# A change to a kernel

A Trainium2 kernel in raw Bass. Each change is traced through the code before it is run; then its result is given, and at the end why.

## The inputs

From the reference program:

~~~python
D_MODEL = 1024
BATCH = 1
SEQ = 256
DEPTH = 4
N_MIXERS = 3
EPS = 1e-6
SB_HEAD_DIM = 64
SB_HEADS = D_MODEL // SB_HEAD_DIM
Q_BLOCK = 128
CHUNK = 128
SG_WIDTH = D_MODEL
SG_GROUPS = 8
SG_HEAD_DIM = SG_WIDTH // SG_GROUPS
SSM_GROUP = 16
SSM_GROUPS = D_MODEL // SSM_GROUP
SSM_STATE = 64
DT_MIN = 1e-3
DT_MAX = 1e-1
D_FF = 2816
CONV_K = 3
N_A = (DEPTH + 2) // 3
N_B = (DEPTH + 1) // 3
N_C = DEPTH // 3
DEPTH_2 = 1
GRID_W = 64
CTX_LEN = 256
ROPE_THETA = 10000.0
V_HEAD_DIM = 128
QK_NOPE_DIM = 128
QK_ROPE_DIM = 64
Q_LORA_RANK = 256
KV_LORA_RANK = 256
MLA_HEADS = D_MODEL // (2 * V_HEAD_DIM)
MLA_WIDTH = MLA_HEADS * V_HEAD_DIM
QK_HEAD_DIM = QK_NOPE_DIM + QK_ROPE_DIM
HGRN_KEY_DIM = 128
HGRN_VAL_DIM = 128
HGRN_HEADS = D_MODEL // (2 * HGRN_VAL_DIM)
HGRN_WIDTH = HGRN_HEADS * HGRN_KEY_DIM
CHUNK_2 = 64
MIX_WIDTH = MLA_WIDTH + HGRN_HEADS * HGRN_VAL_DIM
IN_COLS = sum(IN_SIZES)
D_FF_2 = -(-8 * D_MODEL // (3 * 256)) * 256
_drawn_inputs = setup_inputs
def setup_inputs(seed=0):
    out = dict(first_inputs(seed))
    for name, value in second_inputs(seed + 1).items():
        if name != "x":
            out[name + "_2"] = value
    return out
def setup_inputs(seed=0):
    import zlib
    import numpy as np
    out = dict(_drawn_inputs(seed))
    spreads = {}
    factors = {'sg_norm_g': 2.915,
     'ssm_lam_re': 8.0,
     'ssm_log_dt': 2.725,
     'ssm_b_re': 3.581,
     'ssm_b_im': 3.573,
     'ssm_c_re': 3.613,
     'ssm_c_im': 3.474,
     'ffn_conv_b': 4.426,
     'ctx_2': 4.007,
     'g_norm_mix_2': 3.686,
     'g_norm_ffn_2': 3.736,
     'g_q_norm_2': 8.0,
     'w_uq_2': 2.977,
     'g_kv_norm_2': 8.0,
     'lb_fwd_2': 7.446,
     'lb_bwd_2': 8.0,
     'g_hgrn_norm_2': 8.0}
    for name, (base, spread) in spreads.items():
        noise = np.random.default_rng([zlib.crc32(name.encode()), seed]).standard_normal(out[name].shape)
        drawn = base * np.exp(spread * noise) if base else spread * noise
        out[name] = __import__('jax').numpy.asarray(drawn.astype(out[name].dtype))
    for name, factor in factors.items():
        out[name] = (out[name] * factor).astype(out[name].dtype)
    return out
~~~

## The kernel

This version passes the check below. Parts that the changes do not touch are left out, as marked.

~~~python
from contextlib import ExitStack
import numpy as np
import concourse.bass as bass
from concourse import mybir
F32 = mybir.dt.float32
R32 = mybir.dt.float32r
BF16 = mybir.dt.bfloat16
ALU = mybir.AluOpType
ACT = mybir.ActivationFunctionType
AX = mybir.AxisListType
P = 128
T = 256
D = 1024
KT = D // P
EPS = 1e-6
UNIT = 2048
RING = 3
FF = 2816
# ... lines 19 to 33 stand in the diff
def vector_columns():
    at, n = {}, 0
    for name, k in (("norm_g", 4 * 2 * KT), ("final_norm_g", KT), ("sg_norm_g", KT), ("ssm_d", KT),
                    ("conv", 4 * 2 * FT * 4), ("b_mod", 6 * KT), ("g_mix", KT), ("g_ffn", KT),
                    ("g_q", 2), ("g_kv", 2), ("lb_fwd", 8), ("lb_bwd", 8), ("g_on", 1),
                    ("g_final", KT), ("c", 2 * KT), ("eps", 1),
                    ("lam_re", 32), ("lam_im", 32), ("log_dt", 32)):
        at[name] = n
        n += k
    return at, n
VC, NVEC = vector_columns()
# ... lines 45 to 49 left out
IN0 = STARTS[13]
RAW_USED = (IN0 + 4, IN0 + 5)
# ... lines 52 to 66 left out
def program(nc, wst, vec, cst, xin, sgw, sgb, sbc, ctxin, ropes, out):
    with ExitStack() as ctx:
# ... lines 69 to 72 left out
        raw = sb("raw", [P, RING, UNIT])
        whi = sb("whi", [P, RING, UNIT], R32)
        wlo = sb("wlo", [P, RING, UNIT], R32)
# ... lines 76 to 81 left out
        VEC = sb("VEC", [P, NVEC])
# ... lines 83 to 86 left out
        SCV = sb("SCV", [P, 2 * KT])
        MODV = sb("MODV", [P, 6 * KT, 2])
        MODG = sb("MODG", [P, 2, KT, 2])
        SM = sb("SM", [P, 512])
        PS = ctx.enter_context(nc.psum_tensor("PS", [P, 8, 512], F32))
# ... lines 92 to 102 left out
        def vcol(name, i):
            return VEC[:, VC[name] + i:VC[name] + i + 1]
# ... lines 105 to 142 left out
        DEN, DENI = (MODV[:, 16 * i:16 * i + 16, :].rearrange("p a b -> p (a b)") for i in range(2))
        LR = VEC[:, VC["lam_re"]:VC["lam_re"] + 32]
        LI = VEC[:, VC["lam_im"]:VC["lam_im"] + 32]
        DT = VEC[:, VC["log_dt"]:VC["log_dt"] + 32]
# ... lines 147 to 180 left out
        names = ["const_in", "x_in", "sg_in", "s5_in", "w_hi", "w_lo", "w_used", "pp_taken", "sq_ready",
# ... lines 182 to 187 left out
                 "rot_ready", "x5_ready", "jump", "jump_parts", "y5_ready", "y5_sum", "gelu5", "silu_c", "mod_vec",
                 "ctx_in", "mod_gain", "normed", "wide_taken", "csq", "csum", "crms", "crinv", "cnormed",
# ... lines 190 to 194 left out
        S = {n: sem(n) for n in names}
        w_loaded = [sem(f"w_loaded{i}") for i in range(RING)]
        block = ctx.enter_context(nc.Block())
        @block.sync
        def _(sp):
            sp.dma_start(VEC[:, :], vec).then_inc(S["const_in"], 16)
            sp.dma_start(CST[:, :], cst).then_inc(S["const_in"], 16)
            sp.dma_start(XT[:, :, :], xin).then_inc(S["x_in"], 16)
            for u in range(RING):
                sp.dma_start(raw[:, u, :], wst[u]).then_inc(w_loaded[u], 16)
            def load(u0, j, it=None):
# ... lines 206 to 212 stand in the diff
                    if before in RAW_USED:
                        sp.wait_ge(S["w_used"], before + 1)
                src = wst[u] if it is None else wst[bass.ds(u + step, 1)].squeeze(0)
                sp.dma_start(raw[:, u % RING, :], src).then_inc(w_loaded[u % RING], 16)
            def loads(u0, u1):
                n = (u1 - u0) // RING if not any(u0 <= u + RING < u1 for u in RAW_USED) else 0
                if n > 1:
                    with sp.Fori(0, n) as it:
                        for j in range(RING):
                            load(u0, j, it)
# ... lines 223 to 236 stand in the diff
            def split_hi(s, it=None):
                u, r = unit_of(s), s % RING
                step = 0 if it is None else it
                act.wait_ge(w_loaded[u % RING], 16 * (u // RING + 1) + 16 * step)
                if s >= RING:
                    act.wait_ge(S["w_used"], unit_of(s - RING) + 1 + RING * step)
                act.activation(whi[:, r, :], raw[:, u % RING, :], ACT.Copy).then_inc(S["w_hi"], 1)
            def ahead(u):
                while t.s < limit(u) and t.s <= split_index(u) + 2:
                    split_hi(t.s)
                    t.s += 1
            def used(u, step=0):
                act.wait_ge(S["w_used"], u + 1 + step)
# ... lines 250 to 259 left out
            def norm(shift=None, at=0):
                rms()
                for k in range(KT):
# ... lines 263 to 266 left out
                    else:
                        sh = MODV[:, shift[0] + k, shift[1]:shift[1] + 1]
# ... lines 269 to 277 left out
            def residual():
                def ready(mp):
                    ahead(t.u)
# ... lines 281 to 284 left out
            def ffn(layer, conv=True, aside=None, tail=None):
                u0, q0, up0, hid0 = t.u, t.pp, t.up, t.hid
                def up(j, it=None):
                    k = 0 if it is None else it
                    u = u0 + 2 + 3 * (j // 2 - 1) + j % 2 if j >= 2 else u0 + j
                    act.wait_ge(S["w_used"], u + 1 + 3 * k)
                    if conv:
                        for i in range(2):
                            c = VC["conv"] + (layer * FT + j) * 8 + 4 * i
                            w2 = VEC[:, c + 2:c + 3] if it is None else VEC[:, bass.ds(it * 16 + c + 2, 1)]
                            cb = VEC[:, c + 3:c + 4] if it is None else VEC[:, bass.ds(it * 16 + c + 3, 1)]
# ... lines 296 to 303 left out
                def hidden(h, it=None):
                    k = 0 if it is None else it
                    act.wait_ge(S["hid_ready"] if conv else S["pp_taken"], (up0 if conv else q0) + 2 * h + 2 + 2 * k)
                    if h > 0:
                        act.wait_ge(S["w_used"], u0 + 2 + 3 * h + 3 * k)
# ... lines 309 to 311 left out
                for j in range(2):
                    ahead(u0 + j)
# ... lines 314 to 327 left out
                ahead(t.u)
# ... lines 329 to 338 left out
            def attention():
                for n in range(8):
                    ahead(t.u)
# ... lines 342 to 347 left out
                for n in range(4):
                    ahead(t.u)
# ... lines 350 to 376 left out
            def gating():
                for n in range(4):
                    ahead(t.u)
# ... lines 380 to 388 left out
                for n in range(4):
                    ahead(t.u)
# ... lines 391 to 402 left out
            def sines():
                for i, tab in enumerate((TS, TC)):
                    act.wait_ge(S["s5_angle"], i + 1)
                    act.activation(tab, tab, ACT.Sin, scale=6.283185).then_inc(S["s5_table"], 1)
            def state_space():
                for n in range(4):
                    ahead(t.u)
                    used(t.u)
                    if n == 0:
                        act.wait_ge(S["s5_moved"], 1)
                    act.activation(U5[:, 2 * n:2 * n + 2, :],
                                   PS[:, 4 + t.pp % 2, :].rearrange("p (a b) -> p a b", a=2), ACT.Copy)\
# ... lines 415 to 421 stand in the diff
                    act.activation(y, y, ACT.Gelu_apprx_tanh).then_inc(S["gelu5"], 1)
                    act.wait_ge(S["gelu5"], c + 1)
                    act.activation(XH[:, :, 64 * c:64 * c + 64], y, ACT.Copy).then_inc(S["op_hi"], 1)
                t.op += 4
                def ready(mp):
                    for j in (2 * mp, 2 * mp + 1):
                        ahead(t.u)
                        used(t.u)
                        act.activation(SG[:, j % 2, :], PS[:, 4 + t.pp % 2, T:2 * T], ACT.Sigmoid)\
# ... lines 431 to 434 left out
                ahead(t.u)
                squares(ready)
            def last_mixer():
# ... lines 438 to 442 left out
                def step():
                    ahead(t.u)
# ... lines 445 to 448 left out
                for i, (c, n) in enumerate(((CKV, 512), (CQ, T))):
# ... lines 450 to 476 left out
                ahead(t.u)
# ... lines 478 to 493 left out
                for i in range(6):
# ... lines 495 to 505 left out
                    for _ in range(2 if i < 4 else 0):
# ... lines 507 to 527 left out
                for d in range(2):
                    act.wait_ge(S["scan_r"], d + 1)
                    act.activation(W1, W1, ACT.Exp).then_inc(S["exp_r"], 1)
                    act.wait_ge(S["d1_ready"], d + 1)
                    act.activation(QA[d].rearrange("p h t -> p (h t)"), W2, ACT.Exp).then_inc(S["e1_ready"], 1)
                    act.activation(EQ[d].rearrange("p h t -> p (h t)"), W1, ACT.Exp).then_inc(S["e1_ready"], 1)
                    last = 0 if d else CH - 1
                    act.activation(EL[d], W1.rearrange("p (h c t) -> p h c t", h=4, c=4)[:, :, :, last], ACT.Exp)\
                        .then_inc(S["e1_ready"], 1)
# ... lines 537 to 542 stand in the diff
                act.activation(W3, PS[:, 2:4, :].rearrange("p a b -> p (a b)"), ACT.Sqrt, bias=vcol("eps", 0),
                               scale=1.0 / P).then_inc(S["h_rms"], 1)
                act.wait_ge(S["h_y"], 3)
                act.activation(XH[:, 4:8, 0:T], W1.rearrange("p (h t) -> p h t", h=4), ACT.Copy)\
                    .then_inc(S["op_hi"], 1)
                t.op += 2
                residual()
            act.wait_ge(S["const_in"], 32)
            act.activation(SCV[:, :], VEC[:, VC["c"]:VC["c"] + 2 * KT], ACT.Silu).then_inc(S["silu_c"], 1)
            act.activation(DT, DT, ACT.Exp).then_inc(S["s5_dt"], 1)
            ahead(0)
# ... lines 554 to 558 left out
            ffn(0)
# ... lines 560 to 565 left out
            ffn(1, tail=sines)
# ... lines 567 to 569 left out
            ffn(2)
# ... lines 571 to 579 left out
            ffn(3, aside=context)
# ... lines 581 to 584 left out
            ffn(0, conv=False)
            rms()
        @block.vector
        def _(dve):
            t = Tally()
            def split_lo(s, it=None):
                u, r = unit_of(s), s % RING
                step = 0 if it is None else it
                dve.wait_ge(S["w_hi"], s + 1 + RING * step)
                dve.tensor_tensor(wlo[:, r, :], raw[:, u % RING, :], whi[:, r, :].bitcast(F32), ALU.subtract)\
                    .then_inc(S["w_lo"], 1)
            def ahead(u):
                while t.s < limit(u) and t.s <= split_index(u) + 2:
                    split_lo(t.s)
                    t.s += 1
            def used(u):
                dve.wait_ge(S["w_used"], u + 1)
# ... lines 602 to 609 left out
            def norm(g, src=XT, shift=None, at=0):
                rstd()
                for k in range(KT + 1):
# ... lines 613 to 615 left out
                    if k >= 1:
# ... lines 617 to 619 left out
                        else:
                            dve.wait_ge(S["op_hi"], t.op + k)
                            sh = MODV[:, shift[0] + m, shift[1]:shift[1] + 1]
                            dve.scalar_tensor_tensor(XL[:, m, at:at + T], XN[:, m, :], sh,
                                                     XH[:, m, at:at + T].bitcast(F32), ALU.add, ALU.subtract)\
                                .then_inc(S["op_lo"], 1)
                t.op += KT
            def norm_stream(name):
                rstd()
                for k in range(KT):
# ... lines 630 to 635 stand in the diff
                return lambda k: MODG[:, i, k, s:s + 1]
            def residual():
                for mp in range(4):
                    ahead(t.u)
                    used(t.u)
                    x = XT[:, 2 * mp:2 * mp + 2, :]
                    dve.tensor_tensor(x, PS[:, 4 + t.pp % 2, :].rearrange("p (a b) -> p a b", a=2), x, ALU.add)\
                        .then_inc(S["pp_taken"], 1)
                    t.u += 1
                    t.pp += 1
            def ffn(layer, conv=True, aside=None):
                u0, q0, up0, hid0 = t.u, t.pp, t.up, t.hid
                def up(j, it=None):
                    k = 0 if it is None else it
                    bank = PS[:, 4 + (q0 + j) % 2, :].rearrange("p (a b) -> p a b", a=2)
                    if conv:
                        dve.wait_ge(S["conv0"], up0 + j + 1 + 2 * k)
                        for back in (1, 2):
                            for i in range(2):
                                c = VC["conv"] + (layer * FT + j) * 8 + 4 * i + 2 - back
                                w = VEC[:, c:c + 1] if it is None else VEC[:, bass.ds(it * 16 + c, 1)]
                                y = CA[:, j % 2, i, back:T]
                                ins = dve.scalar_tensor_tensor(y, bank[:, i, 0:T - back], w, y, ALU.mult, ALU.add)
# ... lines 659 to 666 left out
                    else:
# ... lines 668 to 670 left out
                        dve.tensor_tensor(HID[:, j % 2, :], bank[:, 0, :], SG[:, j % 2, :], ALU.mult)\
# ... lines 672 to 677 left out
                for j in range(2):
                    ahead(u0 + j)
# ... lines 680 to 693 left out
                ahead(t.u)
                used(t.u)
                for mp in range(4):
                    if conv:
                        x = XT[:, 2 * mp:2 * mp + 2, :]
                        ins = dve.tensor_tensor(x, PS[:, mp, :].rearrange("p (a b) -> p a b", a=2), x, ALU.add)
                    else:
                        for m in (2 * mp, 2 * mp + 1):
                            ins = dve.scalar_tensor_tensor(XT[:, m, :], PS[:, mp, (m % 2) * T:(m % 2 + 1) * T],
                                                           MODV[:, 5 * KT + m, 0:1], XT[:, m, :],
                                                           ALU.mult, ALU.add)
# ... lines 705 to 710 left out
            def attention():
                for n in range(12):
                    ahead(t.u)
# ... lines 714 to 732 left out
            def gating():
                for n in range(4):
                    ahead(t.u)
# ... lines 736 to 741 left out
                for c in range(2):
                    dve.tensor_tensor_reduce(GJ[:, c, :], GV[:, c, :], GV[:, c, :], 1.0, 0.0, ALU.mult, ALU.add,
# ... lines 744 to 750 left out
                for n in range(2):
                    ahead(t.u + n)
                for g in range(8):
                    if g % 2 == 0:
                        dve.wait_ge(S["mix_ready"], g // 2 + 1)
                    dve.scalar_tensor_tensor(
                        GS[:, g, :].rearrange("p (c t) -> p c t", c=2),
                        PS[:, g // 2, (g % 2) * T:(g % 2 + 1) * T].rearrange("p (c t) -> p c t", c=2),
                        vcol("sg_norm_g", g), GB[:, g, :].unsqueeze(1).broadcast_to([P, 2, P]),
                        ALU.mult, ALU.add).then_inc(S["gs_ready"], 1)
                for n in range(4):
                    if n >= 2:
                        ahead(t.u)
# ... lines 764 to 780 left out
            def turned():
                dve.wait_ge(S["s5_turned"], 1)
                dve.wait_ge(S["s5_clear"], 1)
                for i, b in enumerate((BRE, BIM)):
# ... lines 785 to 789 left out
            def state_space():
                for n in range(4):
                    ahead(t.u)
                    if n == 0:
                        dve.wait_ge(S["s5_xb"], 4)
                        dve.tensor_copy(AR64, AER)
                        dve.tensor_copy(AI64, AEI).then_inc(S["s5_moved"], 1)
                        link(dve.memset(SM[:, 64:128], 0.0))
                    if n == 1:
                        turned()
# ... lines 800 to 806 stand in the diff
                    return v.rearrange("p (a b) -> p a b", a=2)
                def products(s):
                    wk, b = W5[s % 3], 2 * (s % 2)
                    tc, ts, _ = tables(s)
                    dve.wait_ge(S["bu_ready"], s + 1)
                    if s >= 3:
                        dve.wait_ge(S["y5_ready"], s - 2)
                    re, im = PS[:, b:b + 2, 0:T], PS[:, b:b + 2, T:2 * T]
                    dve.tensor_tensor(halves(wk[0]), re, halves(tc), ALU.mult)
# ... lines 816 to 818 left out
                def scans(s):
# ... lines 820 to 823 left out
                    if s >= 4:
                        dve.wait_ge(S["jump"], 2 * (s - 3))
                        for v, j in ((wk[0], JRE), (wk[2], JIM)):
                            v0 = v.rearrange("p (a b) -> p a b", b=64)[:, :, 0]
                            ins = dve.tensor_tensor(v0, v0, j[:, c8], ALU.add)
                        link(ins)
                    dve.tensor_tensor_scan(wk[1], mg, wk[0], 0.0, ALU.mult, ALU.add)
                    dve.tensor_tensor_scan(wk[3], mg, wk[2], 0.0, ALU.mult, ALU.add)\
# ... lines 832 to 836 left out
                    if s < 12:
# ... lines 838 to 843 left out
                        dve.tensor_tensor(JIM[:, c8], JC[:, c8], JD[:, c8], ALU.add).then_inc(S["jump"], 1)
                def outputs(c):
                    tok = slice(64 * c, 64 * c + 64)
                    dve.wait_ge(S["y5_ready"], 4 * c + 4)
                    for k in range(KT):
                        ins = dve.scalar_tensor_tensor(U5[:, k, tok], U5[:, k, tok], vcol("ssm_d", k),
                                                       PS[:, 4 + c % 2, 64 * k:64 * k + 64], ALU.mult, ALU.add)
# ... lines 851 to 854 left out
                for st in range(17):
                    if st < 16:
                        products(st)
                    if st >= 1:
                        scans(st - 1)
                    if st >= 6 and st % 4 == 2:
                        outputs(st // 4 - 1)
                    if st >= 7 and st % 4 == 3:
                        lows(st // 4 - 1)
# ... lines 864 to 878 stand in the diff
                    dve.wait_ge(S["glu_sig"], j + 1)
                    dve.tensor_tensor(CA[:, j % 2, 0, :], PS[:, 4 + t.pp % 2, 0:T], SG[:, j % 2, :], ALU.mult)\
                        .then_inc(S["pp_taken"], 1)
                    dve.wait_ge(S["pp_taken"], t.pp + 1)
                    dve.tensor_tensor(XT[:, j, :], XT[:, j, :], CA[:, j % 2, 0, :], ALU.add)\
                        .then_inc(S["glu_mul"], 1)
                    t.u += 1
                    t.pp += 1
            def last_mixer():
                raw_lb = VEC[:, VC["lb_fwd"]:VC["lb_fwd"] + 16].rearrange("p (d h r) -> p d h r", d=2, h=4)
# ... lines 889 to 892 left out
                link(dve.tensor_tensor(LBS, LBD[:, :, :, 0], LBD[:, :, :, 1], ALU.add))
                link(dve.reciprocal(LBS, LBS))
                link(dve.tensor_tensor(LBV, LBD[:, :, :, 0], LBS, ALU.mult))
                link(dve.tensor_scalar(OML, LBV, -1.0, 1.0, ALU.mult, ALU.add))
                for _ in range(2):
                    ahead(t.u)
                    t.u += 1
                for i, (c, r, g) in enumerate(((CKV, RC, "g_kv"), (CQ, RQ, "g_q"))):
                    ahead(t.u)
# ... lines 902 to 908 left out
                ahead(t.u)
                t.u += 1
                ahead(t.u)
                t.u += 1
                cos, sin = RP[0:64, 0, :], RP[0:64, 1, :]
                def b4(v):
                    return v.unsqueeze(1).broadcast_to([64, 4, T])
                for i, (x, rot, cc, ss) in enumerate((
# ... lines 917 to 922 left out
                    dve.tensor_tensor(x, ta, tb, ALU.add).then_inc(S["roped"], 1)
# ... lines 924 to 944 left out
                for i in range(6):
                    ahead(t.u)
                    t.u += 1
                    for _ in range(2 if i < 4 else 1):
                        item(n)
                        n += 1
                for i in range(2):
                    ahead(t.u)
# ... lines 953 to 960 left out
                for d in range(2):
                    dve.wait_ge(S["sig_ready"], d + 1)
                    for h in range(4):
                        g = GK[d][:, :, h, :]
                        ins = dve.tensor_scalar(g, g, OML[:, d, h:h + 1], LBV[:, d, h:h + 1], ALU.mult, ALU.add)
                    ins.then_inc(S["f_ready"], 1)
                for d in range(2):
                    dve.wait_ge(S["lf_ready"], d + 1)
                    link(dve.tensor_scalar(GK[d], GK[d], -1.0, 1.0, ALU.mult, ALU.add))
                    t1 = W1.rearrange("p (h t) -> p h t", h=4)
                    for h in range(4):
                        for half in range(2):
                            lo = P * ((1 - half) if d == 0 else half)
                            first = lo + P - 1 if d == 0 else lo
                            before = first + 1 if d == 0 else first - 1
                            init = t1[:, h, before:before + 1] if half else 0.0
# ... lines 977 to 979 left out
                            link(dve.tensor_tensor_scan(o, ones, g, init, ALU.mult, ALU.add))
# ... lines 981 to 985 left out
                    if d == 0:
                        link(dve.tensor_tensor_scan(W1, M64, g, 0.0, ALU.mult, ALU.add))
                    else:
                        link(dve.tensor_tensor_scan(W1[:, ::-1], M64, g[:, ::-1], 0.0, ALU.mult, ALU.add))
                    b = W1.rearrange("p (c t) -> p c t", t=CH)
                    mid, end = (CH // 2, 0) if d else (CH // 2 - 1, CH - 1)
                    for tt, at in ((W2, mid), (W3, end)):
                        ins = dve.tensor_tensor(tt.rearrange("p (c t) -> p c t", t=CH), b,
                                                b[:, :, at:at + 1].broadcast_to([P, 16, CH]), ALU.subtract)
# ... lines 995 to 1002 left out
                    dve.tensor_tensor(GK[d][:, 0], W3.rearrange("p (h t) -> p h t", h=4), GK[d][:, 0], ALU.mult)\
                        .then_inc(S["qk_ready"], 1)
                    dve.wait_ge(S["qk_ready"], d + 1)
                kwt = W1, W2
                for d in range(2):
                    dve.wait_ge(S["kwt"], d + 1)
                    dve.tensor_copy(kwt[d], PS[:, 4 + 2 * d:6 + 2 * d, :].rearrange("p a b -> p (a b)"))\
                        .then_inc(S["kwt_out"], 1)
                for d in range(2):
# ... lines 1012 to 1017 stand in the diff
                    for d in range(2):
                        c = 3 - i if d else i
                        r = slice(64 * (c % 2), 64 * (c % 2) + 64)
                        n += 1
                        mask = CST[r, CTB:CTB + CH] if d else tril[r, r]
                        dve.wait_ge(S["at_sum"], n)
                        a4 = lambda v: v.rearrange("p (h t) -> p h t", h=4)
                        for rows, cols in quarters(d):
                            rr = slice(r.start + rows.start, r.start + rows.stop)
                            w = cols.stop - cols.start
                            ins = dve.tensor_tensor(a4(ATS[rr, d, c % 2, :])[:, :, cols], a4(PS[rr, 2 + d, 0:256])[:, :, cols],
                                                    mask[rows, cols].unsqueeze(1).broadcast_to([CH // 2, 4, w]),
# ... lines 1030 to 1034 left out
                    for d in range(2):
                        c = 3 - i if d else i
                        if i < 3:
                            dve.wait_ge(S["su_sum"], 2 * i + d + 1)
                            for h in range(4):
                                ins = dve.scalar_tensor_tensor(
                                    ST[:, d, h, :], ST[:, d, h, :], EL[d][:, h, c:c + 1],
                                    PS[:, 6 + d, h * P:(h + 1) * P], ALU.mult, ALU.add)
# ... lines 1043 to 1055 left out
                for mp in range(4):
                    ahead(t.u)
                    used(t.u)
                    for m in (2 * mp, 2 * mp + 1):
                        b = PS[:, 4 + t.pp % 2, (m % 2) * T:(m % 2 + 1) * T]
                        ins = dve.scalar_tensor_tensor(XT[:, m, :], b, MODV[:, 2 * KT + m, 0:1], XT[:, m, :],
                                                       ALU.mult, ALU.add)
# ... lines 1063 to 1072 left out
            link(dve.tensor_tensor(DEN, DEN, DENI, ALU.add))
            dve.reciprocal(DEN, DEN).then_inc(S["s5_den"], 1)
            ahead(0)
# ... lines 1076 to 1078 left out
            ffn(0)
# ... lines 1080 to 1082 left out
            ffn(1)
# ... lines 1084 to 1086 left out
            ffn(2)
# ... lines 1088 to 1090 left out
            def context():
                dve.wait_ge(S["ctx_in"], 32)
                norm(mod_gain(0, 1), CT, (0, 1), T)
            ffn(3, aside=context)
            norm_stream("final_norm_g")
            norm(mod_gain(0, 0), XT, (0, 0))
            last_mixer()
            norm(mod_gain(1, 0), XT, (3 * KT, 0))
            ffn(0, conv=False)
            norm_stream("g_final")
        @block.tensor
        def _(pe):
            t = Tally()
            def product(dst, stat, mov, first, last, **kw):
                (sh, sl), (mh, ml) = stat, mov
                pe.matmul(dst, sh, mh, start=first, stop=False, **kw)
                pe.matmul(dst, sh, ml, start=False, stop=False, **kw)
                return pe.matmul(dst, sl, mh, start=False, stop=last, **kw)
            def w(slot, a, b):
# ... lines 1110 to 1115 stand in the diff
                t.pp += 1
                return 4 + (t.pp - 1) % 2
            def operand(first, k, per=1):
                if first and k % per == 0:
                    pe.wait_ge(S["op_lo"], t.op + k // per + 1)
            def unit_ready(u):
                pe.wait_ge(S["w_lo"], split_index(u) + 1)
                return split_index(u) % RING
            def features(first=False, per=1):
# ... lines 1125 to 1131 left out
                mm.then_inc(S["w_used"], 1)
                t.u += 1
            def tokens(first=False):
# ... lines 1135 to 1141 left out
                mm.then_inc(S["w_used"], 1)
# ... lines 1143 to 1157 left out
            def ffn(aside=None):
                u0, q0, hid0 = t.u, t.pp, t.hid
                def up(j, it=None):
# ... lines 1161 to 1164 left out
                    pe.wait_ge(S["w_lo"], split_index(u) + 1 + 3 * k)
                    slot = split_index(u) % RING
# ... lines 1167 to 1172 left out
                    mm.then_inc(S["w_used"], 1)
                def down(h, it=None, last=False):
# ... lines 1175 to 1179 left out
                    pe.wait_ge(S["w_lo"], split_index(u) + 1 + 3 * k)
                    slot = split_index(u) % RING
# ... lines 1182 to 1187 left out
                    mm.then_inc(S["w_used"], 1)
# ... lines 1189 to 1275 left out
            def last_mixer():
# ... lines 1277 to 1283 left out
                def unit(kind, first=False):
# ... lines 1285 to 1300 left out
                    mm.then_inc(S["w_used"], 1)
# ... lines 1302 to 1320 left out
                rw = raw[:, t.u % RING, :]
# ... lines 1322 to 1327 left out
                mm.then_inc(S["w_used"], 1)
                t.u += 1
                pe.wait_ge(w_loaded[t.u % RING], 16 * (t.u // RING + 1))
                rw = raw[:, t.u % RING, :]
                for i in range(4):
# ... lines 1333 to 1342 left out
                    mm.then_inc(S["kv_part"] if i < 3 else S["w_used"], 1)
# ... lines 1344 to 1377 left out
                            mm = pe.matmul(PS[:, 3, 0:P], V2[:, k, h * P:(h + 1) * P],
                                           PT[:, j % 2, k * P:(k + 1) * P], start=(k == 0), stop=(k == 3))
                        mm.then_inc(S["mla_o"], 1)
                n = 0
                for i in range(6):
                    unit("one" if i < 4 else "both")
                    for _ in range(2 if i < 4 else 1):
                        item(n)
                        n += 1
# ... lines 1387 to 1399 stand in the diff
                    for h in range(4):
                        for blk in range(2):
                            mm = pe.matmul(PS[:, 2 + d, h * P:(h + 1) * P],
# ... lines 1403 to 1408 stand in the diff
                for i in range(4):
                    for d in range(2):
                        c = 3 - i if d else i
                        r = slice(64 * (c % 2), 64 * (c % 2) + 64)
                        tok = slice(CH * c, CH * c + CH)
                        if i == 0:
                            pe.wait_ge(S["s_ready"], 2)
                        for h in range(4):
                            for rows, cols in quarters(d):
# ... lines 1418 to 1442 left out
                            mm.then_inc(S["h_out"], 1)
                        if i < 3:
                            pe.wait_ge(S["kd_out"], n)
                            for h in range(4):
                                mm = pe.matmul(PS[:, 6 + d, h * P:(h + 1) * P], KDS[r, d, h * P:(h + 1) * P],
                                               HV[r, c // 2, h * P:(h + 1) * P], start=True, stop=True)
                            mm.then_inc(S["su_sum"], 1)
                pe.wait_ge(S["h_sq"], 1)
                for b in range(2):
# ... lines 1452 to 1468 stand in the diff
                for i, xb in enumerate((XBR, XBI)):
                    for k in range(KT):
                        for j in range(2):
                            pos = 8 * (k // 2) + 4 * j + 2 * (k % 2)
                            src = xb[:, pos:pos + 2, :].rearrange("p r n -> p (r n)")
                            mm = pe.matmul(PS[64 * j:64 * j + 64, 2 * i + k // 4, (k % 4) * P:(k % 4 + 1) * P],
                                           src, ident, start=True, stop=True)
                mm.then_inc(S["s5_turned"], 1)
                for n in range(4):
# ... lines 1478 to 1481 left out
                for st in range(18):
                    if st < 16:
                        c, qd, b = st // 4, st % 4, 2 * (st % 2)
                        if st >= 2:
                            pe.wait_ge(S["bu_mult"], st - 1)
                        for j in range(2):
                            rows = slice(64 * j, 64 * j + 64)
                            for kk in range(2):
                                k = 2 * qd + kk
                                for e in range(2):
                                    o = (2 * kk + e) * 64
                                    for ri, bm in ((0, BRE), (T, BIM)):
# ... lines 1494 to 1502 stand in the diff
                        pe.wait_ge(S["rot_ready"], s + 1)
                        pe.wait_ge(S["x5_ready"], s + 1)
                        if c >= 2 and qd == 0:
                            pe.wait_ge(S["y5_sum"], c - 1)
                        for pos in range(8):
                            k, q = 2 * qd + (pos // 2) % 2, 2 * (pos // 4) + pos % 2
                            dst = PS[32 * q:32 * q + 32, 4 + c % 2, 64 * k:64 * k + 64]
                            col = slice(64 * pos, 64 * pos + 64)
                            for i, (cm, x5) in enumerate(((CRE, 0), (CRE, 2), (CIM, 1), (CIM, 3))):
# ... lines 1512 to 1528 left out
            ffn()
            gating()
            ffn()
            state_space()
            ffn()
# ... lines 1534 to 1538 left out
            ffn(context)
# ... lines 1540 to 1542 left out
            ffn()
        @block.gpsimd
        def _(pool):
# ... lines 1546 to 1550 left out
            def discretize():
                big = 12582912.0
                pool.wait_ge(S["op_lo"], 5 * KT + 4)
                def b64(v):
                    return v.unsqueeze(2).broadcast_to([P, 32, 64])
                def b16(v):
                    return v.unsqueeze(2).broadcast_to([P, 32, 16])
# ... lines 1558 to 1561 left out
                link(pool.tensor_scalar(NN, PH, big, None, ALU.add))
                link(pool.tensor_scalar(NN, NN, big, None, ALU.subtract))
                link(pool.tensor_tensor(PH, PH, NN, ALU.subtract))
                link(pool.tensor_tensor(PHT, b64(PH), rt.unsqueeze(1).broadcast_to([P, 32, 64]), ALU.mult))
                for i, (tab, quarter) in enumerate(((TS, 0.0), (TC, 0.25))):
                    link(pool.tensor_scalar(PHN, PHT, quarter, big, ALU.add, ALU.add))
                    link(pool.tensor_scalar(PHN, PHN, big, None, ALU.subtract))
                    if quarter:
                        link(pool.tensor_scalar(PHT, PHT, quarter, None, ALU.add))
# ... lines 1571 to 1574 left out
                link(pool.tensor_scalar(E5, Z5, 1.0 / 7, 1.0, ALU.mult, ALU.add))
                for n in range(6, 1, -1):
                    link(pool.tensor_tensor(E5, E5, Z5, ALU.mult))
                    link(pool.tensor_scalar(E5, E5, 1.0 / n, 1.0, ALU.mult, ALU.add))
                link(pool.tensor_tensor(E5, E5, Z5, ALU.mult))
                for _ in range(8):
                    link(pool.tensor_scalar(T0, E5, 2.0, None, ALU.add))
                    link(pool.tensor_tensor(E5, E5, T0, ALU.mult))
                link(pool.tensor_scalar(MAG, E5, 1.0, None, ALU.add))
# ... lines 1584 to 1593 left out
                link(pool.tensor_tensor(AEI, T0, T1, ALU.add))
                link(pool.tensor_scalar(MAG, ARE, -1.0, None, ALU.add))
                link(pool.tensor_tensor(T0, MAG, LR, ALU.mult))
                link(pool.tensor_tensor(T1, AIM, LI, ALU.mult))
                link(pool.tensor_tensor(T0, T0, T1, ALU.add))
# ... lines 1599 to 1611 left out
                for i, (cf, b) in enumerate(((CFR, bre), (CFI, bim), (CFR, bim), (CFI, bre))):
# ... lines 1613 to 1615 left out
                for g in range(2):
# ... lines 1617 to 1619 left out
                    pool.tensor_tensor(XBI[r, :, h], BT[2][r], BT[3][r], ALU.add).then_inc(S["s5_xb"], 1)
# ... lines 1621 to 1623 left out
            for st in range(17):
                if st < 16:
                    wk = W5[st % 3]
                    pool.wait_ge(S["bu_mult"], st + 1)
                    pool.tensor_tensor(wk[0], wk[0], wk[1], ALU.add)
                    pool.tensor_tensor(wk[2], wk[2], wk[3], ALU.subtract).then_inc(S["v_ready"], 1)
                if st >= 1:
                    s = st - 1
# ... lines 1632 to 1639 left out
def unit_pairs(w, pairs=None):
    k, n = w.shape
    return w.reshape(k // P, P, n // 256, 256).transpose(2, 1, 0, 3).reshape(n // 256, P, -1)
def unit_ffn(w_a, w_g, w_down):
    both = np.stack([w_a.reshape(D, FT, P), w_g.reshape(D, FT, P)], axis=2).reshape(D, FT * 2 * P)
    up, down = unit_pairs(both), w_down.reshape(FT // 2, 2, P, D).transpose(0, 2, 1, 3).reshape(FT // 2, P, -1)
    order = [up[0:2]]
    for h in range(1, FT // 2):
        order += [up[2 * h:2 * h + 2], down[h - 1:h]]
    return np.concatenate(order + [down[-1:]])
def fm(v):
    return v.reshape(-1, P).T
def kernel(**inputs):
    import numpy as _np
    import concourse.bacc as _bacc
    from concourse import mybir as _mybir
    from concourse.bass_utils import run_bass_kernel_spmd as _run
    a = {k: _np.asarray(v) for k, v in inputs.items()}
    ffn = [unit_ffn(a["ffn_w_up"][i][:, :FF], a["ffn_w_up"][i][:, FF:], a["ffn_w_down"][i]) for i in range(4)]
# ... lines 1659 to 1667 stand in the diff
    rows = lambda w: w.reshape(-1, P, w.shape[1]).transpose(1, 0, 2).reshape(P, -1)
    uq = wuq.reshape(256, 4, 192)
    uq = _np.concatenate([uq[:, :, :NOPE].reshape(256, -1), uq[:, :, NOPE:].reshape(256, -1)], axis=1)
    ukv = wukv.reshape(256, 4, 2, P).transpose(0, 2, 1, 3).reshape(256, D)
# ... lines 1672 to 1678 stand in the diff
    taps = _np.concatenate([cw, cb[:, None]], axis=1).reshape(4, 4, 2, FT, P)
    taps = taps.transpose(4, 0, 3, 2, 1).reshape(P, -1)
    lb = lambda v: v.reshape(2, 4, P).transpose(2, 1, 0).reshape(P, 8)
    order = _np.array([4 * (2 * qd + kk) + 2 * j + e for qd in range(4) for j in range(2)
                       for kk in range(2) for e in range(2)])
    pairs = lambda v: v.reshape(32, P)[order].T
    vec = _np.concatenate([
        fm(a["norm_g"].reshape(-1)), fm(a["final_norm_g"]), fm(a["sg_norm_g"][0]), fm(a["ssm_d"][0]), taps,
        fm(a["b_mod_2"][0]), fm(a["g_norm_mix_2"][0]), fm(a["g_norm_ffn_2"][0]), fm(a["g_q_norm_2"][0]),
# ... lines 1688 to 1704 left out
    cst = _np.concatenate([
        _np.eye(P), -1.0 * (i[:, None] >= i[None, :]), -_np.ones((P, P)), _np.ones((P, P)),
        _np.where(i[:, None] < i[None, :], 0.0, -1e30), tri,
        _np.broadcast_to(_np.arange(64), (P, 64)), 1.0 * (i[:, None] % 64 >= _np.arange(64)[None, :]),
        swap], axis=1).astype(_np.float32)
    arrays = {
# ... lines 1711 to 1713 left out
        "sgb": _np.broadcast_to(a["sg_b"][0], (P, 8, P)),
# ... lines 1715 to 1729 left out
~~~

## The check

Each version is built for the chip and then run in the instruction-level simulator with its race detector on. The run must end, and the outputs must be finite and agree with the reference within bounds. A version can fail by a data race, a semaphore race, a deadlock, NaN or inf, wrong values, a read of memory that it has not written, or a refusal by the build. The simulator fills memory that was never written with NaN and refuses most reads of bytes that still belong to an earlier tile.

## Change 1, to the kernel above

~~~diff
--- before.py
+++ after.py
@@ -19,15 +19,20 @@
 FT = FF // P
 HEADS = 16
 PLAN = [("qkv", 12), ("wo", 4), ("ffn", 33), ("sg", 8), ("wo", 4), ("ffn", 33), ("ssm", 4),
-        ("mod", 24), ("glu", 8), ("ffn", 33), ("qkv", 12), ("wo", 4), ("ffn", 33),
-        ("in2", 14), ("wo", 4), ("ffn", 33)]
+        ("mod", 8), ("glu", 8), ("ffn", 33), ("qkv", 12), ("wo", 4), ("ffn", 33),
+        ("in2", 14), ("mod", 16), ("wo", 4), ("ffn", 33)]
 STARTS = [sum(n for _, n in PLAN[:i]) for i in range(len(PLAN) + 1)]
 UNITS = STARTS[-1]
-MOD0, MODN = STARTS[7], 24
+MODS = (STARTS[7], 8), (STARTS[14], 16)
 def split_index(u):
-    return u if u < MOD0 else u - MODN
+    return u - sum(min(max(u - m, 0), n) for m, n in MODS)
 def unit_of(s):
-    return s if s < MOD0 else s + MODN
+    for m, n in MODS:
+        if s >= m:
+            s += n
+    return s
+def is_mod(u):
+    return any(m <= u < m + n for m, n in MODS)
 def quarters(d):
     first, second, whole = slice(0, CH // 2), slice(CH // 2, CH), slice(0, CH)
     return ((first, whole), (second, second)) if d == 0 else ((first, first), (second, whole))
@@ -206,7 +211,7 @@
                 u = u0 + j
                 before = u - RING
                 step = 0 if it is None else it * RING
-                if MOD0 <= before < MOD0 + MODN:
+                if is_mod(before):
                     sp.wait_ge(S["w_used"], before + 1 + step)
                 else:
                     sp.wait_ge(S["w_lo"], split_index(before) + 1 + step)
@@ -223,14 +228,15 @@
                     u0 += n * RING
                 for u in range(u0, u1):
                     load(u, 0)
-            cuts = [RING, MOD0 + RING, MOD0 + MODN + RING, IN0 + RING, IN0 + RING + 12, UNITS + 1]
+            cuts = [RING] + sorted([m + RING for m, _ in MODS] + [m + n + RING for m, n in MODS] + [IN0 + RING])\
+                + [UNITS + 1]
             for a, b in zip(cuts, cuts[1:]):
                 loads(a, b)
             sp.wait_ge(S["normed"], 2 * KT)
             sp.dma_start(out, XT[:, :, :]).then_inc(S["x_in"], 16)
             sp.wait_ge(S["x_in"], 32)
         def limit(u):
-            return MOD0 if u < MOD0 else split_index(UNITS)
+            return next((split_index(m) for m, _ in MODS if u < m), split_index(UNITS))
         @block.scalar
         def _(act):
             t = Tally()
@@ -415,7 +421,7 @@
                         .then_inc(S["pp_taken"], 1)
                     t.u += 1
                     t.pp += 1
-                t.u += MODN
+                t.u += MODS[0][1]
                 for c in range(4):
                     act.wait_ge(S["y5_sum"], c + 1)
                     y = U5[:, :, 64 * c:64 * c + 64]
@@ -537,6 +543,8 @@
                     act.wait_ge(S["e1_ready"], 4 * d + 3)
                     act.activation(W2, W2, ACT.Exp, scale=-1.0).then_inc(S["e1_ready"], 1)
                     act.activation(W3, W3, ACT.Exp, scale=-1.0).then_inc(S["e2_ready"], 1)
+                t.u = sum(MODS[1])
+                ahead(t.u)
                 act.wait_ge(S["h_out"], 1)
                 act.activation(W2, PS[:, 0:2, :].rearrange("p a b -> p (a b)"), ACT.Square).then_inc(S["h_sq"], 1)
                 act.wait_ge(S["h_sum"], 1)
@@ -630,6 +638,15 @@
                     dve.scalar_tensor_tensor(XT[:, k, :], XT[:, k, :], vcol(name, k), RSTD, ALU.mult, ALU.mult)\
                         .then_inc(S["normed"], 1)
                 t.normed += KT
+            def modulated(i, bank, a, b):
+                dve.tensor_tensor(MODV[:, a:b, :], PS[:, bank, 2 * a:2 * b].rearrange("p (a b) -> p a b", b=2),
+                                  VEC[:, VC["b_mod"] + a:VC["b_mod"] + b].unsqueeze(2).broadcast_to([P, b - a, 2]),
+                                  ALU.add).then_inc(S["mod_vec"], 1)
+                dve.wait_ge(S["mod_vec"], i + 1)
+                sc = MODV[:, (3 * i + 1) * KT:(3 * i + 2) * KT, :]
+                name = ("g_mix", "g_ffn")[i]
+                g = VEC[:, VC[name]:VC[name] + KT].unsqueeze(2).broadcast_to([P, KT, 2])
+                dve.scalar_tensor_tensor(MODG[:, i], sc, 1.0, g, ALU.add, ALU.mult).then_inc(S["mod_gain"], 1)
             def gain(i):
                 return lambda k: vcol("norm_g", i * KT + k)
             def mod_gain(i, s):
@@ -800,7 +817,7 @@
                     t.u += 1
                     t.pp += 1
                 dve.wait_ge(S["s5_moved"], 1)
-                t.u += MODN
+                t.u += MODS[0][1]
                 def tables(s):
                     return (AR[:, B0 + 2048 * i + 512 * (s % 4):B0 + 2048 * i + 512 * (s % 4) + 512] for i in range(3))
                 def halves(v):
@@ -864,15 +881,8 @@
                 outputs(3)
                 lows(3)
                 t.op += 4
-                dve.wait_ge(S["w_used"], MOD0 + MODN)
-                dve.tensor_tensor(MODV[:, :, :], PS[:, 7, 0:96].rearrange("p (a b) -> p a b", b=2),
-                                  VEC[:, VC["b_mod"]:VC["b_mod"] + 48].unsqueeze(2).broadcast_to([P, 48, 2]),
-                                  ALU.add).then_inc(S["mod_vec"], 1)
-                dve.wait_ge(S["mod_vec"], 1)
-                for i, name in enumerate(("g_mix", "g_ffn")):
-                    sc = MODV[:, (3 * i + 1) * KT:(3 * i + 2) * KT, :]
-                    g = VEC[:, VC[name]:VC[name] + KT].unsqueeze(2).broadcast_to([P, KT, 2])
-                    dve.scalar_tensor_tensor(MODG[:, i], sc, 1.0, g, ALU.add, ALU.mult).then_inc(S["mod_gain"], 1)
+                dve.wait_ge(S["w_used"], sum(MODS[0]))
+                modulated(0, 7, 0, 16)
                 ahead(t.u)
                 for j in range(KT):
                     ahead(t.u)
@@ -1012,6 +1022,10 @@
                     dve.wait_ge(S["s0_sum"], d + 1)
                     dve.tensor_copy(ST[:, d].rearrange("p h v -> p (h v)"), PS[:, 2 + d, :])\
                         .then_inc(S["s_ready"], 1)
+                dve.wait_ge(S["w_used"], sum(MODS[1]))
+                modulated(1, 0, 16, 48)
+                t.u = sum(MODS[1])
+                ahead(t.u)
                 link(dve.memset(ATS, 0.0))
                 n = 0
                 for i in range(4):
@@ -1110,6 +1124,17 @@
                 return whi[:, slot, a:b], wlo[:, slot, a:b]
             def x(k, a=0, b=T):
                 return XH[:, k, a:b], XL[:, k, a:b]
+            def modulation(bank):
+                u = t.u
+                pe.wait_ge(w_loaded[u % RING], 16 * (u // RING + 1))
+                for m in range(2):
+                    f = 2 * (u - MODS[0][0] if u < sum(MODS[0]) else u - MODS[1][0] + MODS[0][1]) + m
+                    for k in range(KT):
+                        mm = pe.matmul(PS[:, bank, 2 * f:2 * f + 2],
+                                       raw[:, u % RING, k * 256 + m * P:k * 256 + m * P + P],
+                                       SCV[:, 2 * k:2 * k + 2], start=(k == 0), stop=(k == KT - 1))
+                mm.then_inc(S["w_used"], 1)
+                t.u += 1
             def fresh_bank():
                 if t.pp >= 2:
                     pe.wait_ge(S["pp_taken"], t.pp - 1)
@@ -1387,13 +1412,20 @@
                 for i in range(2):
                     unit("both")
                 pe.wait_ge(S["wide_taken"], t.wide)
+                for _ in range(7):
+                    modulation(0)
                 for d in range(2):
+                    if d:
+                        for _ in range(6):
+                            modulation(0)
                     pe.wait_ge(S["kw_ready"], d + 1)
                     for blk in range(2):
                         for h in range(4):
                             mm = pe.transpose(PS[:, 4 + 2 * d + blk, h * P:(h + 1) * P],
                                               GK[d][:, 1, h, blk * P:(blk + 1) * P], ident)
                     mm.then_inc(S["kwt"], 1)
+                for _ in range(3):
+                    modulation(0)
                 kwt = W1, W2
                 for d in range(2):
                     pe.wait_ge(S["kwt_out"], d + 1)
@@ -1403,6 +1435,7 @@
                                            kwt[d][:, blk * 512 + h * P:blk * 512 + (h + 1) * P],
                                            HV[:, 2 + blk, h * P:(h + 1) * P], start=(blk == 0), stop=(blk == 1))
                     mm.then_inc(S["s0_sum"], 1)
+                pe.wait_ge(S["mod_vec"], 2)
                 kw = dict(skip_group_check=True)
                 for b in range(2):
                     pe.matmul(PS[:, b, :], ZB[:, 0:P], ZB[:, :], start=True, stop=False, **kw)
@@ -1452,17 +1485,6 @@
                     mm = pe.matmul(PS[:, 2 + b, :], ones, W2[:, 512 * b:512 * b + 512], start=True, stop=True)
                 mm.then_inc(S["h_sum"], 1)
                 residual(4)
-            def modulation():
-                u = t.u
-                pe.wait_ge(w_loaded[u % RING], 16 * (u // RING + 1))
-                for m in range(2):
-                    f = 2 * (u - MOD0) + m
-                    for k in range(KT):
-                        mm = pe.matmul(PS[:, 7, 2 * f:2 * f + 2],
-                                       raw[:, u % RING, k * 256 + m * P:k * 256 + m * P + P],
-                                       SCV[:, 2 * k:2 * k + 2], start=(k == 0), stop=(k == KT - 1))
-                mm.then_inc(S["w_used"], 1)
-                t.u += 1
             def state_space():
                 pe.wait_ge(S["s5_xb"], 4)
                 pe.wait_ge(S["acc_taken"], t.acc)
@@ -1494,9 +1516,8 @@
                                         mm = pe.matmul(PS[:, b + j, ri + o:ri + o + 64], bm[rows, k, e, :],
                                                        U5[rows, k, 64 * c:64 * c + 64], start=True, stop=True)
                         mm.then_inc(S["bu_ready"], 1)
-                    for _ in range(2 - st % 2):
-                        if t.u < MOD0 + MODN:
-                            modulation()
+                    if st % 2 and t.u < sum(MODS[0]):
+                        modulation(7)
                     if st >= 2:
                         s = st - 2
                         c, qd, wk = s // 4, s % 4, W5[s % 3]
@@ -1659,9 +1680,10 @@
     glu = _np.stack([a["ssm_w_glu"][0][:, :D].reshape(D, KT, P), a["ssm_w_glu"][0][:, D:].reshape(D, KT, P)],
                     axis=2).reshape(D, 2 * D)
     sg = a["sg_w_in"][0]
+    mod = unit_pairs(a["w_mod_2"][0])
     stream = [unit_pairs(a["sb_w_qkv"][0]), unit_pairs(a["sb_w_o"][0]), ffn[0],
               unit_pairs(sg[:, D:]), unit_pairs(sg[:, :D]), unit_pairs(a["sg_w_o"][0]), ffn[1],
-              unit_pairs(a["ssm_w_in"][0]), unit_pairs(a["w_mod_2"][0]), unit_pairs(glu), ffn[2],
+              unit_pairs(a["ssm_w_in"][0]), mod[:MODS[0][1]], unit_pairs(glu), ffn[2],
               unit_pairs(a["sb_w_qkv"][1]), unit_pairs(a["sb_w_o"][1]), ffn[3]]
     win, wuq, wukv = a["w_in_2"][0], a["w_uq_2"][0], a["w_ukv_2"][0]
     col = lambda i, n: unit_pairs(win[:, i:i + n])
@@ -1672,7 +1694,7 @@
     stream += [col(256, 256), col(0, 256), col(1088, 512),
                _np.concatenate([rows(win[:, 512:576]), rows(uq)], axis=1)[None], rows(ukv)[None],
                col(576, 512), col(1600, 512), col(2112, 512), col(2624, 512),
-               unit_pairs(a["w_out_2"][0]), unit_ffn(a["w_up_2"][0], a["w_gate_2"][0], a["w_down_2"][0])]
+               mod[MODS[0][1]:], unit_pairs(a["w_out_2"][0]), unit_ffn(a["w_up_2"][0], a["w_gate_2"][0], a["w_down_2"][0])]
     stream.append(_np.zeros((1, P, UNIT), _np.float32))
     stream = _np.concatenate(stream)
     cw, cb = a["ffn_conv_w"], a["ffn_conv_b"]
~~~

### Trace

**Step 1, the hunks.**
- PLAN: `mod` 24 becomes 8 before glu and 16 after in2. `MODS`, `split_index`, `unit_of` and `is_mod` are rewritten.
- sync: the test of `before` and the `cuts` change. `limit` is rewritten.
- ACT: `t.u += MODS[0][1]`. After the last Exp, `t.u = sum(MODS[1]); ahead(t.u)`.
- DVE: new `modulated(i, bank, a, b)` (MODV, MODG, mod_vec, mod_gain). It is called with (0, 7, 0, 16) in state_space and (1, 0, 16, 48) in last_mixer.
- PE: `modulation(bank)` is moved up, with one call per odd `st` into bank 7. In last_mixer 7, 6 and 3 calls go into bank 0, then a wait on mod_vec 2.
- host: `mod` is cut at 8 and its tail goes before `w_out_2`.

**Step 2, unit numbers.** The starts are ssm 94, mod 98, glu 106, ffn 114, qkv 147, wo 159, ffn 163, in2 196, mod 210, wo 226, ffn 230, end 263. `STARTS[13]` = 196 is still in2 and `STARTS[14]` = 210. The old total was also 263. RAW_USED = (200, 201), the 5th and 6th units of in2, as in the host stream (1+1+2 units come first). `w_mod_2` gives 48·128/256 = 24 units, cut into 8 and 16, so the stream order matches PLAN.

**Step 3, the mapping.** `split_index`: 97→97, 106→98, 209→201, 226→202, 263→239. `unit_of`: 98→106, 201→209, and 202→210→226. These are inverses. The offset was 24, a multiple of RING, and is now 8 between the mod blocks. Does any user assume that s%3 equals u%3? `split_hi` and `split_lo` index whi/wlo by `s % RING` and raw by `u % RING`. PE takes `split_index(u) % RING` for weights and `t.u % RING` for raw. The printed users keep the two apart.

**Step 4, the loads.** cuts = [3, 101, 109, 199, 213, 229, 264].
- 101..108: `before` is 98..105, all mod. n = 2, then two plain loads.
- 109..198: `before` is 106..195, none mod, and split_index is linear there.
- 199..212 contains 203 and 204, so n = 0. Units 203 and 204 wait for w_used 201 and 202.
- 213..228: `before` is 210..225, all mod.
- 229..263: `before` is 226..260, none mod.

No loop mixes two kinds. A mod slot is refilled only after w_used has passed its reader, so each w_loaded semaphore has one DMA in flight. The Trainium skill's DMA page asks for exactly that before a count of 16 can be trusted.

**Step 5, state_space.** PE enters the `st` loop with t.u = 98. Odd `st` 1, 3, ..., 15 issue 98..105, and at 17 the guard `t.u < 106` is false. f runs over 0..15, bank 7 columns 0..31. DVE waits for w_used 106 after `outputs(3)`; PE needs nothing from DVE behind that wait to finish `st` = 15. `modulated(0, 7, 0, 16)` reads `PS[:, 7, 0:32]` as [P,16,2], with b_mod 0..15 as its other input. The shapes agree, and one PSUM input is legal. `sc` = MODV[8:16], already written, and mod_vec 1 is waited for.

Next, ACT and DVE stand at t.u = 106, where `limit` = split_index(210) = 202. For u below 98 it is 98. No split runs into a mod unit.

**Step 6, who reads MODV 16..47 in between?** The context norm and the first modulated norm use shift (0, 1) and (0, 0), columns 0..7, with MODG[0]. Columns 16..23 are read by the last residual, 24..31 by the norm with `3 * KT`, and 40..47 by the last ffn. MODG[1] is read by that norm too. All come after the second `modulated` in DVE program order. Is there a same-engine hazard? `modulated(1, ...)` is followed by `link(dve.memset(ATS, 0.0))` and many semaphore waits, so the gain write has completed long before its reader. DEN and DENI, which alias MODV 0..31, are used only before the first `modulated`.

A wait on mod_gain 2 before ffn(3) would never be met in time. No printed line has one, and `mod_gain(i, s)` goes straight to its return. Lines 571 to 579 are left out.

**Step 7, the second mod block on PE.** After units 208 and 209, t.u = 210. Calls 7+6+3 = 16 end at 226. f = 2·(u−210+8)+m runs 16..47, bank 0 columns 32..95. `modulated` reads `2*16:2*48` = 32:96, with 32 bias columns, into MODV[16:48]; `sc` = MODV[32:40]. All match.

Accumulation: each group of 8 matmuls opens and closes before the next, so the clearing of a bank's bits by `start` harms no open sum. Finished columns keep their data, as the PSUM page of the skill says.

Is bank 0 free? PE has waited for `wide_taken`. The printed kwt uses banks 4..7, s0 uses banks 2 and 3, and the mla output uses bank 3. The readers of the score banks are in left-out lines; the last item precedes the final two `unit("both")` calls, and its later matmuls use the exponentials.

DVE reads bank 0 only after w_used 226. PE clears it with ZB only after `wait_ge(S["mod_vec"], 2)`. That closes both the read-after-write and the write-after-read.

**Step 8, a cycle?** Load 210 waits for w_lo 200, 211 for 201, 212 for 202. DVE's ahead(207) splits up to s = 201, before its gate work. Load 213 waits for w_used 211, and so on to 228, which waits for 226. PE interrupts the block for kw_ready 1 and 2. These need ACT's Exp outputs, all placed before ACT's new `ahead(226)`, and DVE work placed before `wait_ge(w_used, 226)`. The last three units come before PE's wait on kwt_out. DVE then serves kwt_out and s_ready, and only after them waits for 226.

ACT's ahead splits 202, 203 and 204 (units 226, 227, 228). It waits for w_loaded of 228, hence w_used 226, which PE reaches without ACT. The whi slots need w_used 208, 209 and 210, already passed. DVE's `ahead` follows mod_vec 2, so PE is not held. ACT next waits for h_out, which needs no further ACT work. No cycle.

**Step 9, raw and SCV.** PE waits for `w_loaded[u % 3] >= 16*(u//3+1)`: u = 210 gives slot 0, 16·71. Unit 210 is the 71st load of slot 0. SCV is a tensor of its own and no printed line rewrites it; aliases in the left-out lines 105 to 142 and 147 to 180 are not visible.

**Step 10, leftovers.** MOD0 and MODN do not appear in any printed line after the change. `modulated` and `modulation` are defined at the top of their engine blocks, before use. No space grows.

**Step 11, weighing.** No fault follows from the printed lines. The riskiest new access is bank 0 shared by the modulation sums, DVE's read and the ZB clear. It is closed by the wait for w_used 226 and by `pe.wait_ge(S["mod_vec"], 2)`. The remaining doubt lies in left-out readers of bank 0 and left-out waits on mod_gain. The forecast is a pass.

Verdict before the run: it passes the check (chance of passing: 86 in 100).

### Result

The version passed the check.

## Why change 1 passed

A near version failed with a data race:

~~~text
PsumBankConflict: PSUM bank conflict (core 0): PE WRITE(PS) and the earlier Activation READ(PS) both use PSUM bank 4, partitions 0-31, and nothing orders them: the earlier instruction is Activation instruction #397 and engine PE is only synchronized with Activation instructions through #395.
Prior Instruction I-920 : ACT Activation wait:S[w_used]>=107 out=[dt.float32@AR_set+5120:[[20480, 128], [1, 256]]] in=[dt.float32@PS_set+2304:[[4096, 128], [1, 256]], 0, 1, 0] func=ActivationFunctionType.Sigmoid  update:S[glu_sig]++1
[cut]
~~~

From that version to this one:

~~~diff
--- before.py
+++ after.py
@@ -1517,5 +1517,5 @@
                                                        U5[rows, k, 64 * c:64 * c + 64], start=True, stop=True)
                         mm.then_inc(S["bu_ready"], 1)
-                    if st % 2:
+                    if st % 2 and t.u < sum(MODS[0]):
                         modulation(7)
                     if st >= 2:
@@ -1681,7 +1681,8 @@
                     axis=2).reshape(D, 2 * D)
     sg = a["sg_w_in"][0]
+    mod = unit_pairs(a["w_mod_2"][0])
     stream = [unit_pairs(a["sb_w_qkv"][0]), unit_pairs(a["sb_w_o"][0]), ffn[0],
               unit_pairs(sg[:, D:]), unit_pairs(sg[:, :D]), unit_pairs(a["sg_w_o"][0]), ffn[1],
-              unit_pairs(a["ssm_w_in"][0]), unit_pairs(a["w_mod_2"][0]), unit_pairs(glu), ffn[2],
+              unit_pairs(a["ssm_w_in"][0]), mod[:MODS[0][1]], unit_pairs(glu), ffn[2],
               unit_pairs(a["sb_w_qkv"][1]), unit_pairs(a["sb_w_o"][1]), ffn[3]]
     win, wuq, wukv = a["w_in_2"][0], a["w_uq_2"][0], a["w_ukv_2"][0]
@@ -1694,5 +1695,5 @@
                _np.concatenate([rows(win[:, 512:576]), rows(uq)], axis=1)[None], rows(ukv)[None],
                col(576, 512), col(1600, 512), col(2112, 512), col(2624, 512),
-               unit_pairs(a["w_out_2"][0]), unit_ffn(a["w_up_2"][0], a["w_gate_2"][0], a["w_down_2"][0])]
+               mod[MODS[0][1]:], unit_pairs(a["w_out_2"][0]), unit_ffn(a["w_up_2"][0], a["w_gate_2"][0], a["w_down_2"][0])]
     stream.append(_np.zeros((1, P, UNIT), _np.float32))
     stream = _np.concatenate(stream)
~~~

The easiest place to break is the count of `modulation(7)` calls in PE's `for st in range(18)` loop. The eight odd values 1 to 15 take units 98 to 105. `st` = 17 is odd too, and `if st % 2 and t.u < sum(MODS[0]):` stops it, because `t.u` is already 106.

The near version also still streams all 24 modulation units before glu on the host. That changes which weights arrive, not how the engines are ordered, so it is a separate fault from this race. In the loop the near version has only `if st % 2:`, so PE makes a ninth call. That call ends with `mm.then_inc(S["w_used"], 1)` and `t.u += 1`. `w_used` then reaches 107 before any glu matmul has run, while ACT still counts the first glu unit as 106.

The message shows the effect: ACT's Sigmoid has `wait:S[w_used]>=107` and reads `PS_set+2304`. Element 2304 is 4·512 + 256, the second half of bank 4. The surplus increment satisfies the wait, so the read is no longer tied to PE's glu result. PE's write into bank 4 is ordered only behind Activation instruction #395, and the read is #397. The message cuts off PE's instruction; a glu matmul is likely.

The rule comes from the code: a cumulative `w_used` threshold stands for a unit only if PE increments once per unit. That two engines must not touch one PSUM bank and quadrant unordered is stated by both the message and the Trainium skill's PSUM page.

The trace in hindsight. The forecast was right. Step 5 decided it: eight calls, units 98 to 105, and the guard false at `st` = 17, which is exactly what the near version lacked. Recounted starts, cuts, split indices, columns 32 to 95 and load waits agree with the code. One sentence of step 6 is too wide: it places all readers of MODV 16..47 after the second `modulated` in DVE program order, but ACT's `norm` also reads the shift columns 24..31 (`sh = MODV[:, shift[0] + k, shift[1]:shift[1] + 1]`). DVE program order alone does not order that read; it needs a semaphore path.

Step 11 ranked bank 0 as the riskiest access and did not name the guard. Step 6's "has completed long before its reader" rests on `link`, whose body is left out, and on semaphore waits that it does not name. Steps 6, 7 and 9 also leaned on left-out lines: waits on `mod_gain`, readers of bank 0, aliases of `SCV`. The pass settles these for the simulator only; a chip run was not run.

To carry over. When work units that share one cumulative semaphore are moved or thinned out in a loop, count the calls over every trip, drain trips included, and compare the total with what the other engines add to their own unit counter. One surplus increment lets a later consumer's wait pass before its data is written.
